# A change to a kernel

A Trainium2 kernel in Tile. Each change is traced through the code before it is run; then its result is given, and at the end why.

## The inputs

From the reference program:

~~~python
D_MODEL = 1024
BATCH = 1
SEQ = 512
DEPTH = 2
N_MIXERS = 4
HEAD_DIM = 64
ROPE_THETA = 500000.0
ROT_DIM = HEAD_DIM // 4
Q_BLOCK = 128
A_HEADS = 16
A_KV_HEADS = 4
A_WINDOW = 128
B_HEADS = 16
B_Q_RANK = 384
B_KV_RANK = 256
B_NOPE = 64
B_ROPE = 32
B_V = 64
C_HEADS = 16
C_KV_HEADS = 4
C_CMP_LEN = 32
C_CMP_STRIDE = 16
C_CMP_HIDDEN = 128
C_SEL_LEN = 64
C_N_SEL = 16
C_WINDOW = 512
D_HEADS = 8
D_SUB = 64
M_GROUPS = 4
M_PER_GROUP = 8
M_EXPERTS = M_GROUPS * M_PER_GROUP
M_TOPK = 2
M_HIDDEN = 512
LN_EPS = 1e-5
RMS_EPS = 1e-6
D_MIX = D_MODEL
N_GROUPS = 4
GROUP_WIDTH = D_MIX // N_GROUPS
N_HEADS_GROUP = GROUP_WIDTH // HEAD_DIM
CONF_KERNEL = 31
SHORT_KERNEL = 3
FFN_KERNEL = 3
D_FF = 2816
BLOCK_Q = 128
RET_CHUNK = 128
ROPE_BASE = 10000.0
NORM_EPS = 1e-6
N_IN_SLICES = 12
D_IN = N_IN_SLICES * GROUP_WIDTH
_drawn_inputs = setup_inputs
def setup_inputs(seed=0):
    out = dict(first_inputs(seed))
    for name, value in second_inputs(seed + 1).items():
        if name != "x":
            out[name + "_2"] = value
    return out
def setup_inputs(seed=0):
    import zlib
    import numpy as np
    out = dict(_drawn_inputs(seed))
    spreads = {}
    factors = {'b_q_norm': 7.01, 'b_kv_norm': 3.987, 'conf_dw_b_2': 2.848, 'conf_ln_b_2': 5.999}
    for name, (base, spread) in spreads.items():
        noise = np.random.default_rng([zlib.crc32(name.encode()), seed]).standard_normal(out[name].shape)
        drawn = base * np.exp(spread * noise) if base else spread * noise
        out[name] = jnp.asarray(drawn.astype(out[name].dtype))
    for name, factor in factors.items():
        out[name] = (out[name] * factor).astype(out[name].dtype)
    return out
~~~

## The kernel

This version passes the check below. Parts that the changes do not touch are left out, as marked.

~~~python
import math
from contextlib import ExitStack
import numpy as np
import concourse.bass as bass
import concourse.tile as tile
from concourse import mybir
from concourse.bass import ds
F32 = mybir.dt.float32
F32R = mybir.dt.float32r
BF16 = mybir.dt.bfloat16
I32 = mybir.dt.int32
U32 = mybir.dt.uint32
# ... lines 13 to 15 left out
PSUM = bass.MemoryType.PSUM
T = 512
D = 1024
NT = 4
# ... lines 20 to 34 left out
SB_PLAN = (0, 0, ("s", 6), (2, 0), 0, 1, (2, 2), 1, (3, 3), 1, (1, 2), 0, (2, 3), 0, (1, 3), 1, (2, 3), 1, (4, 3))
def host_constants():
    c = {}
    f = np.float32
    pos = np.arange(T, dtype=f)
    def rope_table(inv):
        ang = (pos[:, None] * inv[None, :].astype(f)).astype(f).astype(np.float64)
        cos, sin = np.cos(ang).astype(f), np.sin(ang).astype(f)
        t = np.stack([np.concatenate([cos, cos], 1), np.concatenate([-sin, sin], 1)], 1)
        n = t.shape[2]
        return np.ascontiguousarray(t.reshape(NT, 128, 2, n).transpose(1, 0, 2, 3).reshape(128, NT * 2 * n))
    def inv_rope(rot):
        half = rot // 2
        return (f(1.0) / np.power(f(500000.0), np.arange(half, dtype=f) * f(2.0 / rot), dtype=f)).astype(f)
    c["t_rope_a"] = rope_table(inv_rope(16))
    c["t_rope_b"] = rope_table(inv_rope(32))
    c["t_rot"] = rope_table(np.power(f(10000.0), -np.arange(0, 64, 2, dtype=f) / f(64), dtype=f))
    i = np.arange(128)
    prev = np.where(i[None, :] > i[:, None], 0.0, -BIG).astype(f)
    tri = np.where(i[None, :] <= i[:, None], 0.0, -BIG).astype(f)
    stri = np.where(i[None, :] < i[:, None], 0.0, -BIG).astype(f)
    c["t_ident"] = np.eye(128, dtype=f)
    c["t_mask_a"] = np.concatenate([prev, tri], 1)
    c["t_mask_b"] = np.concatenate([np.zeros((128, 384), f), tri], 1)
    c["t_mask_s"] = np.concatenate([np.zeros((128, 384), f), stri], 1)
    c["t_upper"] = (i[:, None] < i[None, :]).astype(f)
    c["t_ones"] = np.ones((128, 128), f)
    c["t_iota"] = np.broadcast_to(np.arange(1, CAP + 1, dtype=f), (128, CAP)).copy()
    c["t_desc"] = np.broadcast_to(np.arange(8, 0, -1, dtype=f), (128, 8)).copy()
    c["t_blk"] = (i[:, None] // 64 == i[None, :] // 64).astype(f) / f(64)
    blk2 = np.zeros((128, 2), f)
    blk2[:64, 0] = 1.0 / 64
    blk2[64:, 1] = 1.0 / 64
    c["t_blk2"] = blk2
    x = np.arange(T)[None, :] - i[:, None]
    dec = []
    for h in range(4):
        lg = math.log1p(-2.0 ** (-5.0 - h))
        dec.append(np.where(x >= 0, np.exp(np.maximum(x, 0) * lg) * 0.125, 0.0))
    c["t_decay"] = np.stack(dec).astype(f)
    return c
class XT:
    def __init__(self, b, n):
        self.tiles = []
        self.grow(b, n)
    def grow(self, b, n):
        for i in range(0, n, 2):
            if n - i >= 2:
                self.tiles.append((b.bt([128, 2, T], F32R, "xh"), b.bt([128, 2, T], F32R, "xl")))
            else:
                t = b.bt([128, 2, T], F32R, "xhl")
                self.tiles.append((t[:, 0:1], t[:, 1:2]))
    def pair(self, k):
        return self.tiles[k // 2]
    def __getitem__(self, k):
        h, l = self.tiles[k // 2]
        return h[:, k % 2], l[:, k % 2]
class Build:
    def __init__(self, tc, I, out, ctx):
        self.tc, self.nc, self.I, self.out = tc, tc.nc, I, out
        nc = self.nc
        pool = lambda n, **k: ctx.enter_context(tc.tile_pool(name=n, bufs=1, **k))
        self.cst = pool("cst")
        self.bigp = pool("bigp")
        self.wtp = pool("wtp")
        self.smp = pool("smp")
        self.rt = pool("rt")
        self.psp = pool("psp", space=PSUM)
        ctx.enter_context(tc.manual_schedule())
        self.live = self.stream = self.n = 0
        self.queue, self.ready, self.taken = [], [], []
        self.prep_as = PREP["a"]
        self.h = [self.cst.tile([128, D], F32, name=f"h{c}") for c in range(NT)]
        self.mhalf = self.cst.tile([128, 1], F32, name="mhalf")
        self.junk = self.cst.tile([128, 512], BF16, name="junk")
        nc.vector.memset(self.mhalf, -0.5)
        self.tq, self.pre_q, self.deferred = [], iter(()), []
        self.bg = iter(())
    def late_consts(self):
        for n, w in (("ones", 128), ("iota", CAP), ("desc", 8), ("upper", 128), ("blk", 128), ("blk2", 2)):
            setattr(self, n, self.const("t_" + n, [128, w]))
        self.ident16 = self.cst.tile([128, 128], BF16, name="ident16")
        self.nc.vector.tensor_copy(self.ident16, self.ident)
    def const(self, name, shape):
        t = self.cst.tile(shape, F32, name=name)
        self.nc.sync.dma_start(t, self.I[name])
        return t
    def nm(self, p):
        self.n += 1
        return f"{p}{self.n}"
    def bt(self, shape, dt=F32, name="b"):
        self.live += 1
        assert self.live <= NB, "big slots"
        return self.bigp.tile(shape, dt, name=self.nm(name), tag="big", bufs=NB)
    def free(self, n=1):
        self.live -= n
        assert self.live >= 0
        self.pump()
    def wt(self, shape, dt=F32, name="w"):
        return self.wtp.tile(shape, dt, name=self.nm(name), tag="wt", bufs=NWT)
    def sm(self, cols, name="s"):
        if cols <= 16:
            return self.smp.tile([128, cols], F32, name=self.nm(name), tag="sm", bufs=32)
        return self.smp.tile([128, cols], F32, name=self.nm(name), tag="sml", bufs=5)
    def ps(self, shape, name="p", dt=F32):
        return self.psp.tile(shape, dt, name=self.nm(name), tag="ps", bufs=8)
    def push(self, specs, cap):
        self.queue.extend((sp, cap) for sp in specs)
        self.pump()
    def recap(self, cap):
        self.queue = [(sp, cap) for sp, _ in self.queue]
        self.pump()
    def pump(self):
        while self.queue:
            (parts, shape, split), cap = self.queue[0]
            cost = 2 if split else 1
            if self.live + cost + split > NB or self.stream + cost > cap:
                return
            self.queue.pop(0)
            self.live += cost
            self.stream += cost
            st = self.bigp.tile(shape, F32, name=self.nm("st"), tag="big", bufs=NB)
            for dst, src in parts:
                self.nc.sync.dma_start(dst(st), src)
            self.ready.append([st, split, cost, 0])
    def split(self, e, eng=None):
        nc = self.nc
        assert self.live < NB, "big slots"
        st, _, _, _ = e
        shape = list(st.shape)
        hi = self.bigp.tile(shape, F32R, name=self.nm("hi"), tag="big", bufs=NB)
        lo = self.bigp.tile(shape, F32R, name=self.nm("lo"), tag="big", bufs=NB)
        nc.scalar.activation(hi, st, AF.Copy)
        (eng or nc.gpsimd).tensor_tensor(out=lo, in0=st, in1=hi.bitcast(F32), op=ALU.subtract)
        e[0], e[1] = (hi, lo), False
    def part(self, name):
        self.prep_as = PREP[name]
        self.recap(self.prep_as[3])
    def prep(self, n=None, age=None, look=None):
        d = self.prep_as
        n, age, look = (d[i] if x is None else x for i, x in enumerate((n, age, look)))
        for e in self.ready[:look]:
            if n and e[1] and e[3] >= age:
                self.split(e)
                n -= 1
            e[3] += 1
    def take(self):
        assert self.ready, (self.live, self.stream)
        if self.ready[0][1]:
            self.split(self.ready[0], self.nc.vector)
        t, _, cost, _ = self.ready.pop(0)
        self.taken.append(cost)
        return t
    def done(self):
        n = sum(self.taken)
        self.taken = []
        self.stream -= n
        self.free(n)
    def spec(self, ap, k0, nk, c0, n):
        src = ap[k0 * 128:(k0 + nk) * 128, c0:c0 + n].rearrange("(k p) c -> p k c", p=128)
        return ([(lambda t: t, src)], [128, nk, n], True)
    def spec_tm(self, ap, c0, n=512, ks=None):
        ks = list(range(ap.shape[0] // 128)) if ks is None else ks
        return [self.spec(ap, ks[i], min(2, len(ks) - i), c0, n) for i in range(0, len(ks), 2)]
    def mm3(self, p, ah, al, bh, bl, first, last):
        nc = self.nc
# ... lines 201 to 203 left out
    def tm_block(self, xT, order, consume, n=512, lag=None, late=False, hooks={}):
# ... lines 205 to 208 left out
        for t in range(NT):
            s = slice(t * 128, (t + 1) * 128)
# ... lines 211 to 213 left out
            for i, k in enumerate(order):
# ... lines 215 to 229 left out
    def tm_block_k(self, xT, order, consume, n=512, pre=None):
        pp = [self.ps([128, 512])[:, :n] for _ in range(NT)]
        for i, k in enumerate(order):
            if i % 2 == 0:
                hi, lo = self.take()
            for t in range(NT):
                if pre and i == 0:
                    pre(t)
                s = slice(t * 128, (t + 1) * 128)
# ... lines 239 to 260 left out
    def rstd(self, var, eps, out=None):
        nc = self.nc
        n = var.shape[1]
        r = self.sm(n)
# ... lines 265 to 277 left out
    def ln_chunk(self, c, gb, between=None, st=None):
        nc = self.nc
        h = self.h[c]
        if st is None:
            st = self.sm(12)
            self.ln_half(c, 0, st)
        self.ln_half(c, 1, st)
        mv = self.sm(2)
# ... lines 286 to 290 left out
        for s in (slice(0, 512), slice(512, 1024)):
            nc.vector.scalar_tensor_tensor(h[:, s], h[:, s], r, gb[1][:, s], op0=ALU.mult, op1=ALU.add)
    def rstd2(self, ss, eps):
        nc = self.nc
        r = self.sm(1)
# ... lines 296 to 299 left out
    def ln_parts(self, c, gb, su):
        nc = self.nc
        h = [self.h[c][:, q * 512:(q + 1) * 512] for q in range(2)]
        nm, v = self.sm(1), self.sm(2)
        nc.vector.tensor_scalar(nm, su[:, 0:1], su[:, 1:2], -1.0 / D, op0=ALU.add, op1=ALU.mult)
        for q in range(2):
            nc.scalar.activation(self.junk, h[q], AF.Square, bias=nm, accum_out=v[:, q:q + 1])
# ... lines 307 to 309 left out
        for q in range(2):
            nc.vector.scalar_tensor_tensor(x[q], h[q], nm, gb[0][:, q * 512:(q + 1) * 512], op0=ALU.add, op1=ALU.mult)
# ... lines 312 to 315 left out
    def t_chunk(self, srcs, c):
# ... lines 317 to 320 left out
        s = slice(c * 128, (c + 1) * 128)
        for j in range(2):
            p = self.ps([128, 4, 128])
            for k in range(4):
                nc.tensor.transpose(p[:, k], srcs[j][:, k * 128:(k + 1) * 128], self.ident)
# ... lines 326 to 334 left out
    def rope(self, x, tab, nh, half):
        nc = self.nc
        n = nh * half * 2
        tmp = self.sm(n) if n <= 128 else self.wt([128, n], F32, "rp")
        tmp = tmp.rearrange("p (h d) -> p h d", d=2 * half)
        cos = tab[:, 0:1, :].to_broadcast([128, nh, 2 * half])
        s0 = tab[:, 1:2, 0:half].to_broadcast([128, nh, half])
        s1 = tab[:, 1:2, half:2 * half].to_broadcast([128, nh, half])
        nc.vector.tensor_tensor(out=tmp[:, :, 0:half], in0=x[:, :, half:2 * half], in1=s0, op=ALU.mult)
        nc.vector.tensor_tensor(out=tmp[:, :, half:2 * half], in0=x[:, :, 0:half], in1=s1, op=ALU.mult)
        nc.vector.tensor_tensor(out=x, in0=x, in1=cos, op=ALU.mult)
        nc.vector.tensor_tensor(out=x, in0=x, in1=tmp, op=ALU.add)
    def step(self, n=1):
        for _ in range(n):
            next(self.bg, None)
    def weave(self, *gens):
        gens = list(gens)
        while gens:
            for g in list(gens):
                try:
                    next(g)
                except StopIteration:
                    gens.remove(g)
    def specs_a(self):
# ... lines 359 to 362 left out
        for half in range(2):
            for gp in range(2):
                v = wo[gp * 512:(gp + 1) * 512, half * 512:(half + 1) * 512].rearrange("(q f d) c -> q d f c", q=2, f=4)
# ... lines 366 to 368 left out
    def layer_a(self):
        nc, I = self.nc, self.I
        s, o = self.specs_a()
        x = I["x"][0]
        self.ident = self.const("t_ident", [128, 128])
# ... lines 374 to 378 left out
        rt = self.sm(128)
        nc.sync.dma_start(rt, I["t_rope_a"])
        rt = rt.rearrange("p (a b c) -> p a b c", a=NT, b=2)
# ... lines 382 to 384 left out
        sink = self.sm(16)
# ... lines 386 to 390 left out
        def eat(dst, nh):
            def f(t, p):
                d = dst[t // 2][:, t % 2]
                nc.scalar.copy(d, p)
                self.rope(d[:, :nh * 64].rearrange("p (h d) -> p h d", d=64)[:, :, 0:16], rt[:, t], nh, 8)
# ... lines 396 to 408 left out
        next(q0)
# ... lines 410 to 417 left out
        def tr_q(q):
            qTs = [self.bt([128, 2, T], F32, "qT") for _ in range(2)]
            qT.extend(qTs[j // 2][:, j % 2] for j in range(4))
            for j in range(4):
                p = self.ps([128, T])
                for t in range(NT):
                    nc.tensor.transpose(p[:, t * 128:(t + 1) * 128], qq[q][t // 2][:, t % 2, j * 128:(j + 1) * 128], self.ident)
                (nc.vector.tensor_copy if j % 2 else nc.scalar.copy)(qT[4 * q + j], p)
        def tr_k(g):
            p = self.ps([128, T])
            for t in range(NT):
                nc.tensor.transpose(p[:, t * 128:(t + 1) * 128], kd[t // 2][:, t % 2, g].rearrange("p a d -> p (a d)"), self.ident)
            (nc.vector.tensor_copy if g % 2 else nc.scalar.copy)(kT[g], p)
        next(q0)
        next(q0)
# ... lines 433 to 437 left out
        next(q1)
# ... lines 439 to 445 left out
        def S_(u, mid=None):
# ... lines 447 to 450 left out
            bs = slice(b * 128, (b + 1) * 128)
            mx, nm, es, sums = self.sm(8), self.sm(8), self.sm(8), self.sm(8)
            hs = slice(8 * q, 8 * q + 8)
            P[u] = {}
            for g in range(2):
                pe = [self.ps([128, 2, 256]) for _ in range(2)]
                for m in range(2):
                    for i in range(2):
                        r = slice(i * 64, (i + 1) * 64)
# ... lines 460 to 469 left out
            nc.vector.scalar_tensor_tensor(nm, mx, scale, sink[:, hs], op0=ALU.mult, op1=ALU.max)
            nc.vector.tensor_tensor(out=es, in0=sink[:, hs], in1=nm, op=ALU.subtract)
            nc.vector.tensor_scalar(nm, nm, -1.0, None, op0=ALU.mult)
            st[u] = nm, es, sums
        def E_(u, i):
            nm, es, sums = st[u]
            for h in range(4 * i, 4 * i + 4):
                x = P[u][h]
                nc.scalar.activation(x, x, AF.Exp, bias=nm[:, h:h + 1], scale=scale, accum_out=sums[:, h:h + 1])
            if i:
                nc.scalar.activation(es, es, AF.Exp)
        def N_(u):
            nm, es, sums = st.pop(u)
# ... lines 483 to 492 left out
        def PT_(u):
            PT[u] = []
            nkb = width(u) // 128
            for gi in range(2):
                for kb in range(nkb):
                    pt = self.ps([128, 4, 128])
                    for hh in range(4):
                        nc.tensor.transpose(pt[:, hh], P[u][4 * gi + hh][:, kb * 128:(kb + 1) * 128], self.ident)
                    y = self.wt([128, 4, 128], F32, "PT")
                    (nc.vector.tensor_copy if kb else nc.scalar.copy)(y, pt)
# ... lines 503 to 516 left out
        def O_(u):
            q, b = u // 4, u % 4
            po = out.pop(u)
            bs = slice(b * 128, (b + 1) * 128)
            self.split_to(*((*(x[:, :, bs] for x in oT.pair(4 * q + k)), po[:, k:k + 2]) for k in (0, 2)))
        S_(0)
        E_(0, 0)
        E_(0, 1)
        next(q1)
        N_(0)
        S_(1)
        E_(1, 0)
        def attend():
            for u in range(8):
                if u == 2:
                    tr_q(1)
                    oT.grow(self, 4)
                    gb.extend([self.brow(I["ln_g"][0, 0]), self.brow(I["ln_b"][0, 0])])
                PT_(u)
                if u < 7:
                    E_(u + 1, 1)
                if u < 6:
                    S_(u + 2, lambda: N_(u + 1))
                elif u == 6:
                    N_(7)
                if u:
                    O_(u - 1)
                if u == 0:
                    next(q1)
                if u == 1:
                    for _ in q1:
                        pass
                    self.free(8)
                    self.part("a")
                yield
                PV_(u)
                if u < 6:
                    E_(u + 2, 0)
            O_(7)
            yield
        self.proj_ln(oT, gb, attend(), {6: 1, 7: 1}, 12)
        self.free(8)
    def proj_ln(self, oT, gb, side, at, nfree):
        nc = self.nc
        st = [self.sm(12) for _ in range(NT)]
        def eat(half):
            def f(t, p):
                hc = self.h[t][:, half * 512:(half + 1) * 512]
                nc.vector.scalar_tensor_tensor(hc, hc, ALPHA, p, op0=ALU.mult, op1=ALU.add)
                if half:
                    self.ln_chunk(t, gb, st=st[t])
                    self.after(t)
                else:
                    self.ln_half(t, 0, st[t])
            return f
        k8 = list(range(8))
        main = self.tm_block_k(oT, k8, eat(0))
        for i, _ in enumerate(side):
            for _ in range(at.get(i, 0)):
                next(main)
        for _ in main:
            pass
        self.free(nfree)
        self.recap(NB)
        for _ in self.tm_block(oT, k8, eat(1), hooks=self.hooks):
            pass
        self.free(2)
    def specs_moe(self, l):
        g, u, d = self.I["moe_w_gate"][l], self.I["moe_w_up"][l], self.I["moe_w_down"][l]
        s = []
        for p in range(NE // 2):
            for w in (g, u):
                for k in (0, 2, 4, 6):
                    for e in (2 * p, 2 * p + 1):
                        s.append(([(lambda t: t, w[e].rearrange("(p k) c -> p k c", k=8)[:, k:k + 2])], [128, 2, 512], False))
            for k in range(4):
                for e in (2 * p, 2 * p + 1):
                    s.append(([(lambda t: t, d[e].rearrange("(p k) c -> p k c", k=4)[:, k:k + 1])], [128, 1, 1024], False))
        return s
    def moe_begin(self, l):
        nc, I = self.nc, self.I
        self.hh = [self.bt([128, D], F32R, "hh") for _ in range(NT)]
        self.hl = [self.bt([128, D], F32R, "hl") for _ in range(NT)]
        self.wr = self.rt.tile([128, 8, 36], F32, name=self.nm("wr"), tag="wr")
        nc.sync.dma_start(self.wr[:, :, 0:4], I["moe_w_group"][l].rearrange("(k p) c -> p k c", p=128))
        nc.sync.dma_start(self.wr[:, :, 4:36], I["moe_w_expert"][l].rearrange("(k p) c -> p k c", p=128))
        t = lambda n, *sh: self.rt.tile([128, NT, *sh], F32, name=self.nm(n), tag=n)
        self.rg = {n: t(n, w) for n, w in (("gl", 4), ("gy", 4), ("es", 8), ("m8", 8), ("ee", 16), ("top", 2), ("sel", 32), ("R", 32))}
        self.R = self.rg["R"]
        self.st0 = {"P": self.wt([128, NT, 2 * CAP], F32R, "P"), "px": [self.ps([128, 64, 8]) for _ in range(2)]}
        self.xr, self.pl = {}, {}
    def moe_x(self, c):
        nc = self.nc
        xs = self.xr[c] = []
        for j in range(2):
            p = self.ps([128, 4, 128])
            for k in range(4):
                d0 = (4 * j + k) * 128
                nc.tensor.transpose(p[:, k], self.h[c][:, d0:d0 + 128], self.ident)
            x = self.wt([128, 4, 128], F32, "xr")
            nc.scalar.copy(x, p)
            xs.append(x)
# ... lines 619 to 627 stand in the diff
        el = pl[:, 4:36].rearrange("p (g e) -> p g e", e=8)
        gm, gf = (g["top"][:, c, i:i + 1] for i in range(2))
        gy, es, m8, ee, sel = (g[n][:, c] for n in ("gy", "es", "m8", "ee", "sel"))
        ge = [128, 4, 8]
        nc.vector.tensor_reduce(gm, pl[:, 0:4], axis=AX, op=ALU.max)
        yield
        nc.vector.scalar_tensor_tensor(gy, pl[:, 0:4], gm, self.desc[:, 0:4], op0=ALU.is_equal, op1=ALU.mult)
        yield
        nc.vector.tensor_reduce(gf, gy, axis=AX, op=ALU.max)
        yield
        gyb = gy[:, :, None].to_broadcast(ge)
        t32 = self.rtile([128, 4, 8])
        nc.vector.scalar_tensor_tensor(t32, gyb, gf, el, op0=ALU.is_equal, op1=ALU.mult)
        yield
        nc.scalar.copy(g["gl"][:, c], pl[:, 0:4])
        nc.vector.tensor_reduce(es, t32.rearrange("p g e -> p e g"), axis=AX, op=ALU.add)
        yield
        nc.vector.max(m8, es)
        yield
        ix = self.rt.tile([128, 8], U32, name=self.nm("ix"), tag="ix", bufs=4)
        nc.vector.max_index(ix, m8, es)
        yield
        sh = [128, 2, 8]
        ee = ee.rearrange("p (i e) -> p i e", i=2)
        nc.vector.scalar_tensor_tensor(ee, ix[:, 0:2, None].to_broadcast(sh), 1.0, self.iota[:, None, 0:8].to_broadcast(sh),
                                       op0=ALU.add, op1=ALU.is_equal)
        yield
        e12 = self.sm(8)
        nc.vector.tensor_tensor(out=e12, in0=ee[:, 0], in1=ee[:, 1], op=ALU.add)
        yield
        nc.vector.scalar_tensor_tensor(sel.rearrange("p (g e) -> p g e", e=8), gyb, gf, e12[:, None, :].to_broadcast(ge),
                                       op0=ALU.is_equal, op1=ALU.mult)
        yield
    def moe_rank(self, c):
        nc, sel = self.nc, self.rg["sel"]
        pr = self.ps([128, 2, 32])
        for d in range(c):
            nc.tensor.matmul(pr, self.ones, sel[:, d:d + 1].to_broadcast([128, 2, 32]), start=(d == 0), stop=False)
        yield
        nc.tensor.matmul(pr, self.upper, sel[:, c:c + 2], start=(c == 0), stop=False)
        nc.tensor.matmul(pr[:, 1], self.ones, sel[:, c], start=False, stop=True)
        yield
        yield
        nc.vector.scalar_tensor_tensor(self.R[:, c:c + 2], pr, 1.0, sel[:, c:c + 2], op0=ALU.add, op1=ALU.mult)
        yield
        sh = [128, 2, 2, CAP]
        nc.vector.tensor_tensor(out=self.st0["P"][:, c:c + 2].rearrange("p c (e j) -> p c e j", e=2),
                                in0=self.R[:, c:c + 2, 0:2, None].to_broadcast(sh),
                                in1=self.iota[:, None, None, :].to_broadcast(sh), op=ALU.is_equal)
        yield
    def moe_parts(self, c):
        nc = self.nc
        nc.scalar.activation(self.hh[c], self.h[c], AF.Copy)
        nc.gpsimd.tensor_tensor(out=self.hl[c], in0=self.h[c], in1=self.hh[c].bitcast(F32), op=ALU.subtract)
    def rtile(self, shape):
        n = int(np.prod(shape[1:]))
        t = self.rt.tile([128, n], F32, name=self.nm("r"), tag="rs" if n <= 32 else "rb", bufs=5 if n <= 32 else 1)
        if len(shape) == 3:
            return t.rearrange("p (a b) -> p a b", a=shape[1])
        return t.rearrange("p (a b c) -> p a b c", a=shape[1], b=shape[2])
    def moe_weights(self):
        nc, g = self.nc, self.rg
        g4, e8, ge = [128, NT, 4], [128, NT, 8], [128, NT, 4, 8]
        col = lambda i: g["top"][:, :, i]
        bc = lambda x, sh: x[:, :, None].to_broadcast(sh)
        gl, gy, m8 = g["gl"], g["gy"], g["m8"]
        e1, e2 = g["ee"][:, :, 0:8], g["ee"][:, :, 8:16]
        nc.vector.tensor_tensor(out=gl, in0=gl, in1=bc(col(0), g4), op=ALU.subtract)
        nc.scalar.activation(gl, gl, AF.Exp)
        r = self.sm(NT)
        nc.vector.tensor_tensor(out=r, in0=m8[:, :, 1], in1=m8[:, :, 0], op=ALU.subtract)
        nc.scalar.activation(r, r, AF.Exp)
        nc.vector.tensor_tensor(out=gy, in0=gy, in1=bc(col(1), g4), op=ALU.is_equal)
        gs = self.sm(NT)
        nc.vector.tensor_reduce(gs, gl, axis=AX, op=ALU.add)
        nc.vector.reciprocal(gs, gs)
        w1 = self.sm(NT)
        nc.vector.tensor_scalar(w1, r, 1.0, None, op0=ALU.add)
        nc.vector.reciprocal(w1, w1)
        nc.vector.tensor_tensor(out=w1, in0=w1, in1=gs, op=ALU.mult)
# ... lines 708 to 714 left out
        Wt = self.rt.tile([128, NT, 32, 3], BF16, name=self.nm("Wt"), tag="Wt")
# ... lines 716 to 730 left out
    def moe_pick(self, st, c, j):
        for n, src in enumerate((self.hh, self.hl)):
            self.nc.tensor.matmul(st["px"][j], st["P"][:, c], src[c][:, j * 512:(j + 1) * 512],
                                  start=(c == 0 and n == 0), stop=(c == NT - 1 and n == 1))
    def moe_xg(self, st, j):
# ... lines 736 to 738 left out
        for kh in range(2):
            o, i = st["xg"][kh][:, :, j * 64:(j + 1) * 64], st["px"][j][:, :, kh * 4:(kh + 1) * 4].rearrange("s p k -> s k p")
            (nc.vector.tensor_copy if j else nc.scalar.copy)(o, i)
# ... lines 742 to 748 left out
    def moe_back(self, st):
# ... lines 750 to 753 left out
            nc.tensor.matmul(pw, P16[:, c], st["W"][:, c], start=(c == 0), stop=(c == NT - 1))
        ws = self.sm(1)
        for e in range(2):
            r = slice(e * 64, (e + 1) * 64)
            nc.vector.tensor_reduce(ws[r], pw[r, e], axis=AX, op=ALU.add)
        pc = self.ps([128, NT, 128], dt=BF16)
        for c in range(NT):
            nc.tensor.transpose(pc[:, c], P16[:, c], self.ident16)
        C = self.wt([128, NT, 128], F32R, "C")
        nc.scalar.copy(C, pc)
        st.update(ws=ws, C=C)
    def moe_xT(self, st):
        nc = self.nc
        st["xT"] = []
        for kh in range(2):
            p = self.ps([128, 4, 128])
            for k in range(4):
                nc.tensor.transpose(p[:, k], st["xg"][kh][:, k], self.ident)
            x = self.wt([128, 4, 128], F32, "xT")
            (nc.vector.tensor_copy if kh else nc.scalar.copy)(x, p)
            st["xT"].append(x)
    def moe_in(self, st, take):
        nc = self.nc
        p = self.ps([128, 512])
        for k in range(0, 8, 2):
            we = [take(), take()]
            for kk in (k, k + 1):
                for e in range(2):
                    r = slice(e * 64, (e + 1) * 64)
                    nc.tensor.matmul(p[r], st["xT"][kk // 4][:, kk % 4, r], we[e][:, kk - k], start=(kk == 0), stop=(kk == 7))
            self.done()
        return p
    def moe_gate(self, st, take):
        p = self.moe_in(st, take)
        st["sg"] = self.wt([128, 512], F32, "sg")
        self.nc.scalar.activation(st["sg"], p, AF.Silu)
    def moe_up(self, st, take):
        p = self.moe_in(st, take)
        hid = st["hid"] = self.wt([128, 4, 128], F32, "hid")
        self.nc.vector.tensor_tensor(out=hid.rearrange("s k p -> s p k"), in0=st["sg"].rearrange("s (p k) -> s p k", k=4),
                                     in1=p.rearrange("s (p k) -> s p k", k=4), op=ALU.mult)
    def moe_hT(self, st):
        nc = self.nc
        p = self.ps([128, 4, 128])
        for k in range(4):
            nc.tensor.transpose(p[:, k], st["hid"][:, k], self.ident)
        st["hT"] = self.wt([128, 4, 128], F32, "hT")
        nc.scalar.copy(st["hT"], p)
    def moe_down(self, st, take):
        nc = self.nc
        pd = [self.ps([128, 512]) for _ in range(2)]
        for k in range(4):
            we = [take(), take()]
            for j in range(2):
                for e in range(2):
                    r = slice(e * 64, (e + 1) * 64)
                    nc.tensor.matmul(pd[j][r], st["hT"][:, k, r], we[e][:, 0, j * 512:(j + 1) * 512], start=(k == 0), stop=(k == 3))
            self.done()
        st["y"] = []
        for j in range(2):
            yh, yl = self.wt([128, 512], F32R, "yh"), self.wt([128, 512], F32R, "yl")
            nc.scalar.activation(yh, pd[j], AF.Copy, scale=st["ws"])
            nc.vector.scalar_tensor_tensor(yl, pd[j], st["ws"], yh.bitcast(F32), op0=ALU.mult, op1=ALU.subtract)
            st["y"].append((yh, yl))
    def moe_combine(self, st, first, last=None):
        nc = self.nc
        for i in range(8):
            j, c = (i % 2, i // 2) if last else (i // 4, i % 4)
            yh, yl = st["y"][j]
            py = self.ps([128, 512])
            nc.tensor.matmul(py, st["C"][:, c], yh, start=True, stop=False)
            nc.tensor.matmul(py, st["C"][:, c], yl, start=False, stop=True)
            hc = self.h[c][:, j * 512:(j + 1) * 512]
            if not last:
                nc.vector.scalar_tensor_tensor(hc, hc, ALPHA if first else 1.0, py, op0=ALU.mult, op1=ALU.add)
                continue
            if not j:
                su = self.sm(2)
            nc.vector.scalar_tensor_tensor(hc, hc, 1.0, py, op0=ALU.mult, op1=ALU.add, accum_out=su[:, j:j + 1])
            if j:
# ... lines 834 to 847 stand in the diff
            self.ready.insert(16 + c, [t, False, 0, 0])
        self.weave(self.moe_route(0), self.moe_route(1))
        r2 = self.moe_rank(2)
        self.weave(self.moe_rank(0), self.moe_route(2), self.moe_route(3))
        next(r2)
        for j in range(2):
            self.moe_pick(st, 0, j)
            self.moe_pick(st, 1, j)
        self.weave(r2)
        for j in range(2):
            self.moe_pick(st, 2, j)
            self.moe_pick(st, 3, j)
            self.moe_xg(st, j)
        self.moe_xT(st)
        self.moe_p16(st)
        self.moe_weights()
    def moe_main(self, l, before, last):
        nc = self.nc
        np_ = NE // 2
        self.moe_start()
        sts = [{"R": self.R[:, :, 2 * p:2 * p + 2], "W": self.Wt[:, :, 2 * p:2 * p + 2]} for p in range(np_)]
        sts[0].update(self.st0)
        for p, st in enumerate(sts):
            if p == 2:
                self.moe_combine(sts[p - 1], False)
                if OVERFLOW:
                    self.moe_overflow(l)
                self.recap(28)
            nx = sts[p + 1] if p + 1 < np_ else None
            if nx:
                self.moe_onehot(nx)
            else:
                self.free(8)
                before()
            self.moe_gate(st, self.take)
            if p == 0:
                self.moe_back(st)
                self.moe_most()
            if p and p != 2:
                self.moe_combine(sts[p - 1], p == 1)
            self.moe_up(st, self.take)
            if nx:
                self.moe_gather(nx)
            self.moe_hT(st)
            if nx:
                self.moe_xT(nx)
            if p == 1:
                self.recap(24)
            self.moe_down(st, self.take)
            if p == 0:
                for c in range(NT):
                    nc.gpsimd.tensor_tensor(out=self.h[c], in0=self.hh[c].bitcast(F32), in1=self.hl[c].bitcast(F32), op=ALU.add)
        self.moe_combine(sts[-1], False, last)
    def moe_most(self):
        nc = self.nc
        m = self.sm(1)
        nc.vector.tensor_reduce(m, self.R.rearrange("p c e -> p (c e)"), axis=AX, op=ALU.max)
        p = self.ps([128, 128])
        nc.tensor.transpose(p[:1], m, self.ident)
        self.most = self.rt.tile([1, 1], I32, name=self.nm("mi"), tag="mi")
        nc.vector.tensor_reduce(self.most, p[:1], axis=AX, op=ALU.max)
    def moe_overflow(self, l):
        nc, tc, I = self.nc, self.tc, self.I
        x = self.bigp.tile([128, 1024], F32, name=self.nm("Rx"), tag="big", bufs=NB)
        R = x[:, 0:128].rearrange("p (c e) -> p c e", c=NT)
        Wt, wx = (x[:, i:i + 192].bitcast(BF16).rearrange("p (c e k) -> p c e k", c=NT, k=3) for i in (128, 320))
        most = nc.values_load(self.most[0:1, 0:1], min_val=0, max_val=T)
        with tc.If(most > CAP):
            nc.vector.tensor_copy(R, self.R)
            nc.vector.tensor_copy(Wt, self.Wt)
            with tc.For_i(0, (T - 1) // CAP, 1):
                nc.vector.tensor_scalar(R, R, float(-CAP), None, op0=ALU.add)
                with tc.For_i(0, NE // 2, 1) as p:
                    def dyn():
                        for w in (I["moe_w_gate"][l], I["moe_w_up"][l]):
                            v = w.rearrange("(a two) (p k) c -> a two p k c", two=2, k=8)
                            for k in (0, 2, 4, 6):
                                for e in range(2):
                                    yield v[ds(p, 1), e, :, k:k + 2], [128, 2, 512]
                        v = I["moe_w_down"][l].rearrange("(a two) (p k) c -> a two p k c", two=2, k=4)
# ... lines 928 to 931 left out
                    dy = [self.bigp.tile([128, 1024], F32, name=self.nm("dy"), tag="big", bufs=NB) for _ in range(2)]
                    def take():
                        src, shape = next(it)
# ... lines 935 to 955 left out
        I = self.I
# ... lines 957 to 967 left out
    def start_b(self):
        nc, I = self.nc, self.I
        rt = self.wt([128, NT, 2, 32], F32, "rt")
        nc.sync.dma_start(rt.rearrange("p a b c -> p (a b c)"), I["t_rope_b"])
# ... lines 972 to 981 left out
        def down(t):
            self.flush(t)
            s = slice(t * 128, (t + 1) * 128)
# ... lines 985 to 987 left out
            ss = self.sm(4)
            pp = [self.ps([128, 512]), self.ps([128, 512])[:, :160]]
            for b in (1, 0) if t else (0, 1):
# ... lines 991 to 995 left out
                if b:
                    nc.scalar.copy(c1[:, :128], pp[1][:, :128])
                    nc.vector.tensor_copy(c1[:, 192:224], pp[1][:, 128:160])
                    nc.scalar.activation(jk[:, 0:128], pp[1][:, 0:128], AF.Square, accum_out=ss[:, 2:3])
                    self.rope(c1[:, 192:224].rearrange("p (h d) -> p h d", h=1), rt[:, t], 1, 16)
# ... lines 1001 to 1011 left out
            def rest():
                nc.tensor.transpose(pkr[:96, s], c1[:, 128:224], self.ident)
                p, p2 = self.ps([128, 4, 128]), self.ps([128, 4, 128])
                for f in range(3):
                    nc.tensor.transpose(p[:, f], c0[:, f * 128:(f + 1) * 128], self.ident)
                nc.tensor.transpose(p2[:, 0], c0[:, 384:512], self.ident)
                nc.tensor.transpose(p2[:, 1], c1[:, 0:128], self.ident)
# ... lines 1019 to 1030 left out
        self.b0 = rt, cq, ckv, pkr, rest[3]
    def layer_b(self):
        nc, I = self.nc, self.I
        for _ in self.down:
            pass
        rt, cq, ckv, pkr, rest3 = self.b0
# ... lines 1037 to 1041 left out
        def q_step(g, t, ws):
# ... lines 1043 to 1045 left out
            s = slice(t * 128, (t + 1) * 128)
# ... lines 1047 to 1054 left out
            nc.scalar.copy(d.rearrange("p j (x d) -> p j x d", d=64)[:, :, 0:3:2],
# ... lines 1056 to 1058 left out
            tmp = self.sm(128).rearrange("p (j e d) -> p j e d", j=2, e=2)
            tab = rt[:, t]
# ... lines 1061 to 1076 left out
        def v_step(g, t, ws):
# ... lines 1078 to 1080 left out
            s = slice(t * 128, (t + 1) * 128)
# ... lines 1082 to 1088 left out
            (nc.scalar.copy if t % 2 else nc.vector.tensor_copy)(V[g][:, t].rearrange("p h d -> p (h d)"), p)
# ... lines 1090 to 1108 left out
        def T_(u):
            qT[u] = []
            for i in range(2):
                m = 96 + 32 * i
                p = self.ps([128, T])
                for t in range(NT):
                    nc.tensor.transpose(p[:m, t * 128:(t + 1) * 128], Q[u // 2][t // 2][:, t % 2, u % 2, 64 * i:64 * i + m], self.ident)
# ... lines 1116 to 1123 left out
        def S_(u):
# ... lines 1125 to 1127 left out
            mx, rs = self.sm(8), self.sm(8)
# ... lines 1129 to 1169 left out
        next(fl), next(fl)
        rest3()
        for i in range(2):
            nc.scalar.copy(ring[1][:64, i], pkr[:64])
            nc.vector.tensor_copy(ring[0][64:96, i], pkr[64:96])
        for _ in range(8):
            next(fl)
# ... lines 1177 to 1181 left out
        for _ in range(4):
            next(fl)
        N_(0, st[1])
        oT = XT(self, 0)
        def attend():
            for u in range(8):
# ... lines 1188 to 1194 left out
                for i in range(5):
                    next(fl, None)
# ... lines 1197 to 1208 left out
        I = self.I
# ... lines 1210 to 1221 left out
    def columns(self, n, blocks, tag):
# ... lines 1223 to 1225 left out
        for m in range(blocks):
            nc.tensor.transpose(p[:, m], raw[:n, m], self.ident[:n, :n])
        t = self.rt.tile([128, blocks, n], F32, name=self.nm("cp"), tag=tag)
# ... lines 1229 to 1241 left out
    def pre_start(self, c):
        nc = self.nc
        x = [self.wt([128, 512], F32, "xn") for _ in range(2)]
        ss = self.sm(2)
# ... lines 1246 to 1257 left out
    def pre_finish(self, n=2):
        for _ in range(n):
            next(self.pre_q, None)
# ... lines 1261 to 1266 left out
    def post_norm(self, g, src, c, ss, sg):
# ... lines 1268 to 1274 left out
        for s, y in ((slice(0, 512), sg), (slice(512, 1024), x)):
# ... lines 1276 to 1278 left out
    def fm_split(self, n, consume):
        ws = [self.take() for _ in range(n)]
        pp = [self.ps([128, T]) for _ in range(n)]
        for s in (slice(0, 256), slice(256, 512)):
            self.flush(1 if s.start == 0 else 3)
            xT = self.xT
            for i, ((hi, lo), p) in enumerate(zip(ws, pp)):
# ... lines 1286 to 1295 left out
    def rope_to(self, dst, src, tab, nh, half):
        nc = self.nc
        n = nh * half * 2
        tmp = self.wt([128, n], F32, "rp").rearrange("p (h d) -> p h d", d=2 * half)
        nc.vector.tensor_tensor(out=tmp[:, :, 0:half], in0=src[:, :, half:2 * half], in1=tab[:, 1:2, 0:half].to_broadcast([128, nh, half]), op=ALU.mult)
        nc.vector.tensor_tensor(out=tmp[:, :, half:2 * half], in0=src[:, :, 0:half], in1=tab[:, 1:2, half:2 * half].to_broadcast([128, nh, half]), op=ALU.mult)
        nc.vector.tensor_tensor(out=dst, in0=src, in1=tab[:, 0:1, :].to_broadcast([128, nh, 2 * half]), op=ALU.mult)
        nc.gpsimd.tensor_tensor(out=dst, in0=dst, in1=tmp, op=ALU.add)
    def mix(self, l):
        nc, I = self.nc, self.I
# ... lines 1306 to 1313 left out
        mT.tiles = [None] * 4
# ... lines 1315 to 1345 left out
        def sb(j):
# ... lines 1347 to 1350 left out
            for b in (3, 2, 0, 1):
                for i in range(2):
                    r = slice(i * 64, (i + 1) * 64)
# ... lines 1354 to 1394 left out
        def eat_v(v):
            return lambda t, p: nc.scalar.copy(v[:, t], p)
# ... lines 1397 to 1404 left out
        S = [sb(0), sb(1)]
# ... lines 1406 to 1418 left out
        def units(n, taps):
            for _ in range(n):
                next(blk, None)
                self.step(taps)
        for op in SB_PLAN:
            if op in (0, 1):
                next(S[op])
# ... lines 1426 to 1437 left out
        def tr_r(j):
            for b in range(2):
                p = self.ps([128, T])
                for t in range(NT):
                    nc.tensor.transpose(p[:, t * 128:(t + 1) * 128], rqt[b][:, t, j * 128:(j + 1) * 128], self.ident)
                (nc.vector.tensor_copy if b else nc.scalar.copy)(rqk[j][:, b], p)
        var = self.ps([128, NT, 2, 2])
        oc = []
        def ret(j):
# ... lines 1447 to 1449 left out
            for b in range(NT):
                n = (NT - b) * 128
                for i in range(2):
                    r = slice(i * 64, (i + 1) * 64)
# ... lines 1454 to 1464 left out
            nc.scalar.copy(o, po)
# ... lines 1466 to 1477 left out
        def ret_end():
            vs_ = self.sm(16)
# ... lines 1480 to 1482 left out
            for j in range(2):
                p = self.ps([128, T])
                for t in range(NT):
                    for i in range(2):
                        nc.tensor.matmul(p[i * 64:(i + 1) * 64, t * 128:(t + 1) * 128], rs[:, t, j, i:i + 1].to_broadcast([128, 64]),
                                         self.ident, start=True, stop=True)
# ... lines 1489 to 1493 left out
        def sc_c(p):
            c = self.wt([128, T], F32, "c")
            nc.scalar.copy(c, p)
# ... lines 1497 to 1515 left out
        def conf():
# ... lines 1517 to 1531 left out
            v4 = self.sm(NT)
# ... lines 1533 to 1536 left out
            for t in range(NT):
                nc.tensor.matmul(p[:, t * 128:(t + 1) * 128], rs[:, t:t + 1].to_broadcast([128, 128]), self.ident, start=True, stop=True)
# ... lines 1539 to 1547 left out
        next(R[0])
        self.free(2)
        self.fm(xT, sc_c)
        next(R[0])
        self.fm(xT, sc_h)
        next(R[0])
        next(R[1])
        self.fm(xT, sc_h)
        next(R[0])
        next(R[1])
        self.fm(xT, r_g)
        next(R[1])
        c = conf()
        next(c)
        self.fm(xT, r_g)
        next(R[1])
        e = ret_end()
        next(e)
        next(c)
        self.fm(xT, sc_b(0))
        next(c)
        next(e)
        self.fm(xT, sc_b(1))
        next(e)
# ... lines 1572 to 1576 left out
    def out_norm(self, xT, order, g, parts=None):
# ... lines 1578 to 1581 left out
        def add(half, t, p):
            if parts is None:
                return p
            x = parts[half][t // 2][:, t % 2]
            nc.vector.tensor_tensor(out=x, in0=x, in1=p, op=ALU.add)
            return x
        def eat0(t, p):
            sss.append(self.sm(3))
# ... lines 1590 to 1606 left out
    def transpose_causal(self, P):
        nc = self.nc
        PT = [[None] * 4, [None] * 4]
        both = None
        for i in range(2):
            for kbs in ((0,), (1, 3), (2,)):
# ... lines 1613 to 1616 left out
                for kb in kbs:
                    n = (NT - kb) * 128
                    for b in range(kb, NT):
                        nc.tensor.transpose(p[:, o + (b - kb) * 128:o + (b - kb + 1) * 128], P[i][b][:, kb * 128:(kb + 1) * 128], self.ident)
# ... lines 1621 to 1625 left out
                (nc.scalar.copy if (kbs[0] + i) % 2 else nc.vector.tensor_copy)(x[:, :o], p[:, :o])
# ... lines 1627 to 1634 left out
        I = self.I
# ... lines 1636 to 1641 left out
    def ffn(self, l):
        nc, I = self.nc, self.I
# ... lines 1644 to 1669 left out
        def put(half):
            def g(t, p):
                nc.scalar.copy(f[half][t // 2][:, t % 2], p)
            return g
        for half in range(2):
            for _ in self.tm_block_k(aT, list(range(FP)), put(half)):
# ... lines 1676 to 1686 left out
    def run(self):
        nc, I = self.nc, self.I
        def to_moe(l):
            def f(c):
# ... lines 1691 to 1695 left out
                if c > 1:
                    self.moe_parts(c - 2)
# ... lines 1698 to 1703 left out
        for l in range(2):
# ... lines 1705 to 1725 left out
            def last(c, su):
                A = lambda: next(lns[c])
                M = lambda k: next(lns[k])
# ... lines 1729 to 1732 left out
                def B(k):
                    next(lns[k])
# ... lines 1735 to 1740 left out
                def X(k):
                    next(self.pq[k], None)
# ... lines 1743 to 1767 left out
                else:
                    B(2)
                    self.prep(2, age=0, look=6)
                    next(self.down)
# ... lines 1772 to 1815 left out
~~~

## The check

Each version is built for the chip and then run in the instruction-level simulator with its race detector on. The run must end, and the outputs must be finite and agree with the reference within bounds. A version can fail by a data race, a semaphore race, a deadlock, NaN or inf, wrong values, a read of memory that it has not written, or a refusal by the build. The simulator fills memory that was never written with NaN and refuses most reads of bytes that still belong to an earlier tile. Tile gives a tile its slot at its first write; tiles of one tag take their slots in the order in which the code first writes them, while other ready work may be reordered; a deadlock over slots is found when the kernel is built.

## Change 1, to the kernel above

~~~diff
--- before.py
+++ after.py
@@ -619,9 +619,18 @@
     def moe_logits(self, c):
         nc = self.nc
         xs = self.xr.pop(c)
+        p = self.ps([128, 128])
+        half = [slice(64 * i, 64 * i + 36) for i in range(2)]
+        for k in range(8):
+            nc.tensor.matmul(p[half[k % 2]], self.wr[:, k], xs[k // 4][:, k % 4], start=(k < 2), stop=(k > 5))
+        yield
+        lt = self.sm(128)
+        for r in half:
+            nc.scalar.copy(lt[r], p[r])
         pl = self.pl[c] = self.ps([128, 36])
-        for k in range(8):
-            nc.tensor.matmul(pl, xs[k // 4][:, k % 4], self.wr[:, k], start=(k == 0), stop=(k == 7))
+        for i, r in enumerate(half):
+            nc.tensor.matmul(pl, lt[r], self.ident[r, r], start=(i == 0), stop=(i == 1))
+        yield
     def moe_route(self, c):
         nc, g = self.nc, self.rg
         pl = self.pl.pop(c)
@@ -834,14 +843,21 @@
                 last(c, su)
     def moe_start(self):
         nc, st = self.nc, self.st0
+        L = [self.moe_logits(c) for c in range(NT)]
         self.moe_x(0)
+        self.moe_x(1)
+        next(L[0])
+        self.moe_x(2)
+        next(L[0])
+        next(L[1])
         self.moe_parts(2)
-        for c in range(NT):
-            if c < 3:
-                self.moe_x(c + 1)
-            if c == 1:
-                self.moe_parts(3)
-            self.moe_logits(c)
+        next(L[1])
+        next(L[2])
+        self.moe_x(3)
+        next(L[2])
+        next(L[3])
+        next(L[3])
+        self.moe_parts(3)
         for c, (parts, shape, _) in enumerate(self.hs):
             t = self.h[c].rearrange("p (k c) -> p k c", k=shape[1])
             nc.sync.dma_start(t, parts[0][1])
~~~

### Trace

1. The diff, hunk by hunk.
 - `moe_logits` becomes a generator with two `yield`s. It takes a new PSUM tile `p` [128,128] (tag `ps`, 8 slots), written at partitions 0-35 and 64-99 by matmuls with `self.wr[:, k]` as stationary operand.
 - It takes a new SBUF tile `lt` = `self.sm(128)` (tag `sml`, 5 slots) and copies both halves of `p` into it.
 - `pl` [128,36] (tag `ps`) is now written by two matmuls from `lt[r]` and `self.ident[r, r]`.
 - `moe_start` drives four generators with `next`, interleaved with `moe_x` and `moe_parts`.

2. Generator drive. Each `L[c]` needs two `next` calls. The order is: x0, x1, L0, x2, L0, L1, parts 2, L1, L2, x3, L2, L3, L3, parts 3. That is two calls for each of L0 to L3. Each first call pops `self.xr[c]`, which `moe_x(c)` filled earlier: L0 after x0, L1 after x1, L2 after x2, L3 after x3. All four `self.pl[c]` exist before `moe_route(c)` pops them. The call count closes.

3. First matmul group. `self.wr[:, k]` is [128,36] and `xs[k // 4][:, k % 4]` is [128,128], so the output is 36 x 128, and `p[0:36]` or `p[64:100]` has that shape. 128 fp32 columns take 512 bytes, inside one bank. For k=0: half 0, start. For k=1: half 1, start. For k=2 to 5: neither flag. For k=6 and 7: stop.
 Does the start of k=1 clear the bits of half 0? The Trainium skill's PSUM page gives the zero region as the bank times the 32-partition quadrants written. Half 0 writes quadrants 0 and 1, half 1 writes quadrants 2 and 3. They are disjoint, so neither partial sum is lost. The contraction uses all 128 rows in both halves, so only the column tile differs (0 and 64), and different column tiles may use disjoint partitions of one bank at once. This group closes.

4. The copies. `nc.scalar.copy(lt[r], p[r])` covers partitions 0-35 and 64-99, all 128 columns, fp32, from PSUM to SBUF. Exactly those rows were written by the matmuls. Rows 36-63 and 100-127 of `p` and `lt` stay unwritten; are they read? The later matmuls take `lt[r]`, with the same slices, so no unwritten byte is read.

5. Arithmetic of the second group. `lt[r]` has K=36 and 128 columns; `self.ident[r, r]` is 36 x 36, for r=64:100 the diagonal block, again an identity. The result is `lt[r].T`, 128 tokens x 36 logits. Half 0 holds the sum over even k, half 1 over odd k; adding them gives the full sum over eight k. `start=(i == 0)`, `stop=(i == 1)` is one proper accumulation group. The value intended is right, up to fp32 rounding order. `self.ident` is loaded in `layer_a` by `self.ident = self.const("t_ident", [128, 128])`, before any of this.

6. Where in the array do those two matmuls run? i=0: the operands start at SBUF partition 0 with 36 rows. i=1: the operands start at partition 64 with 36 rows. The row position follows the start partition of the operands, so 36 rows take a 64-row tile at row 0 and a 64-row tile at row 64. Both have 128 output columns at partition 0, so both write all four quadrants of the single bank that holds `pl`.
 Question: what orders the write of i=1 after the write of i=0? Both are TensorE instructions on one tile, `nc.tensor.matmul(pl, lt[r], self.ident[r, r], ...)`. No other engine touches `pl` in between, and no yield stands between the two. The loop issues them next to each other. i=1 does wait for its own copy `lt[64:100]`, but that is a wait on ScalarE, not on the completion of matmul i=0; with both copies finished, nothing separates the two.

7. Is queue order enough? The Trainium skill's PSUM page says that different row tiles may not access one PSUM bank at the same time and that software must synchronise them; two TensorE writes from different row tiles of one tiling mode into one bank and quadrant raise the collision error at 4 or more fp32 columns per matmul, here 36. The TensorE page describes row tiles whose matmuls start about 4 ns apart, thus overlapping; completion in program order does not keep their writes from overlapping in time. Tile gives two TensorE instructions on one bank queue order only, which is stated to be insufficient across row tiles. So the two writes into `pl` conflict, for c=0, 1, 2 and 3 alike.
 Could the accumulation flags make it safe? The flags decide add or overwrite; they order nothing.

8. Do other lines place row halves in one bank? `moe_in` and `moe_down` contract over 128 rows and split only the output partitions; column tiles. In `ret_end` the split is `p[i * 64:(i + 1) * 64, ...]` with a full-height identity, again column tiles. `S_` of `layer_a` slices r by 64 and holds two tiles `pe`, but its matmul lines are left out. So the printed lines give no case that would clear `pl`.

9. Slots. `ps`: `px` holds 2 through `moe_start`. At x3: px 2, pl0, pl1, p2, and two transposes, 7 of 8. At the last L3: px 2, pl0 to pl2, p3 and pl3, 7 of 8. Each `p` is released by its own two copies, which need nothing later. `sml`: each `lt` lives from its copies to the two matmuls; four in all against 5 slots, and none waits for a later one. `wt`: at most the xr pairs of two chunks are unread before an x2 is asked for, since L0's first call precedes `moe_x(2)`; the limit `NWT` is in left-out lines. No deadlock shows.

10. Moved parts. `moe_parts(2)` and `moe_parts(3)` read `self.h[2]` and `self.h[3]`; the DMA into `self.h[c]` comes after both in the code, and Tile orders that write after the reads. `moe_pick` reads `hh[3]` later. These close.

11. Weighing. Call order, shapes, zero regions, written bytes and slots close. One fault remains: the two row-tile matmuls, K rows 0-35 and 64-99, accumulate into the same bank of `pl` with only queue order between them. It occurs in the first layer's first router chunk and on every chunk after. No build rule in the printed lines refuses it, so it is met in the run as a PSUM bank conflict. The forecast is a failure of the data-race kind.

Verdict before the run: it fails with a data race (chance of passing: 14 in 100).

### Result

The version failed with a data race.

~~~text
PsumBankConflict: PSUM bank conflict (core 0): PE WRITE(p382_1846) and the earlier PE WRITE(p382_1846) both use PSUM bank 5, partitions 0-31, and nothing orders them: the earlier instruction is PE instruction #797 and engine PE is only synchronized with PE instructions through #796. PSUM collision: two Tensor Engine matmuls from different row tiles (stationary operands at SBUF partitions 0 and 64, tiling mode 64x128) write the same PSUM bank quadrant (partitions 0-127 and 0-127) without ordering. The PE array runs different row tiles of one tiling mode concurrently; on trn2 this is NRT error 1004 (PSUM_COLLISION) at 4 or more fp32 columns per matmul and silently wrong sums at 1-2 columns.
Prior Instruction I-1847 :  PE Matmult wait:S[Activation_49]>=183 out=[dt.float32@p382_1846_set:[[36, 128], [1, 36]]] in=[dt.float32@t_ident_82_set:[[128, 36], [1, 36]], dt.float32@s381_1843_set:[[128, 36], [1, 128]]] start_tensor_calc=True stop_tensor_calc=False tile_size=(64, 128) tile_position=(0, 0)  update:S[PE_49]++1
Current Instruction I-1848 :  PE Matmult wait:S[Activation_49]>=184 out=[dt.float32@p382_1846_set:[[36, 128], [1, 36]]] in=[dt.float32@t_ident_82_set+8256:[[128, 36], [1, 36]], dt.float32@s381_1843_set+8192:[[128, 36], [1, 128]]] start_tensor_calc=False stop_tensor_calc=True tile_size=(64, 128) tile_position=(64, 0)  update:S[PE_49]++1
~~~

## Trying a fix

Steps 6 and 7 of the trace found this. Instructions I-1847 and I-1848, tile positions (0, 0) and (64, 0), are the two matmuls into `pl`, here p382_1846 in bank 5. Their `wait:` fields name only the Activation semaphore. The repair must give both one row tile.

~~~diff
--- before.py
+++ after.py
@@ -626,9 +626,10 @@
         yield
         lt = self.sm(128)
+        nc.vector.memset(lt, 0.0)
         for r in half:
             nc.scalar.copy(lt[r], p[r])
         pl = self.pl[c] = self.ps([128, 36])
         for i, r in enumerate(half):
-            nc.tensor.matmul(pl, lt[r], self.ident[r, r], start=(i == 0), stop=(i == 1))
+            nc.tensor.matmul(pl, lt, self.ident[:, r], start=(i == 0), stop=(i == 1))
         yield
     def moe_route(self, c):
~~~

Both matmuls now contract over all 128 rows, so they share one row tile and queue order suffices. `self.ident[:, r]` picks rows 0-35 or 64-99, giving the same sum. Rows 36-63 and 100-127 meet zero weights, and the memset keeps NaN out of them. Slot counts stay at 5 and 8. The memset becomes the first write of `lt`, on VectorE; a left-out user of `sml` or a close routing tie is the remaining risk, a small one. Chance of passing: 88 in 100.

The patched version passed the check.

The run confirms that two full-height matmuls into `pl` pass; the patched version was not run on a chip. The patch cures the fault. It gives up the 64-row tiles of the second group and adds a VectorE write per chunk, while the split of the first group stays. "The repair must give both one row tile" is too strong: two PSUM banks with a later sum would also remove the conflict.

## Why change 1 failed

The rule stands in the Trainium skill's PSUM page: different row tiles of one tiling mode may not write one bank quadrant at once, and queue order does not keep them apart. The page measured the collision error at 4 or more fp32 columns per matmul, so a chip can raise that error too. Before the change, all eight matmuls into `pl` contracted over 128 rows, which is one row tile, so queue order was enough.

The trace in hindsight. The forecast was right, by the right cause. Steps 6 and 7 decided it, and they hold. Step 9 is false in one point: it lets `px` hold 2 slots through `moe_start`, but a tile takes its slot at its first write, and the printed lines first write `px` in `moe_pick`, after the four generators have been driven. Both places recount as 5 of 8 instead of 7, which leaves its finding about `ps` standing. Step 3's group, split by output partitions, was not reported, and it stays unchanged in the patched version, which passed. Step 8 could not judge the `S_` lines, and step 9 left `NWT` open; both rested on left-out lines. The failing run ended at the conflict, so its later values were first checked in the patched version.

To carry over. When a contraction is split into row slices that start at different partitions, check whether the pieces write the same quadrant of one PSUM bank, whether they accumulate or not: different row tiles of one tiling mode need ordering there, or separate banks, or one row tile, as with full-height matmuls, whose extra rows must then be written and multiplied by zero.
